# A change to a kernel

A Trainium2 kernel in raw Bass. Each change is traced through the code before it is run; then its result is given, and at the end why.

## The inputs

From the reference program:

~~~python
D_MODEL = 1024
BATCH = 1
SEQ = 256
DEPTH = 4
N_MIXERS = 3
CHUNK = 64
LN_EPS = 1e-5
RMS_EPS = 1e-6
L2_EPS = 1e-6
DN_ALPHA = (2 * DEPTH) ** 0.25
DN_BETA = (8 * DEPTH) ** -0.25
D_FF = ((8 * D_MODEL + 3 * 256 - 1) // (3 * 256)) * 256
GDN_DK = 128
GDN_DV = 128
GDN_HEADS = D_MODEL // GDN_DK
GDN_KEY = GDN_HEADS * GDN_DK
GDN_VAL = GDN_HEADS * GDN_DV
GDN_CONV = 4
GDN_QKV = 2 * GDN_KEY + GDN_VAL
GDN_IN = GDN_QKV + GDN_VAL + 2 * GDN_HEADS
HGRN_DK = 128
HGRN_HEADS = D_MODEL // HGRN_DK
HGRN_DV = D_MODEL // HGRN_HEADS
HGRN_IN = 4 * D_MODEL
GLA_HEADS = 4
GLA_KEY = D_MODEL // 2
GLA_DK = GLA_KEY // GLA_HEADS
GLA_VAL = D_MODEL
GLA_DV = GLA_VAL // GLA_HEADS
GLA_RANK = 16
GLA_TAU = 16.0
GLA_IN = 2 * GLA_KEY + 2 * GLA_VAL + GLA_RANK
N_GDN = (DEPTH + 2) // 3
N_HGRN = (DEPTH + 1) // 3
N_GLA = DEPTH // 3
F32 = jnp.float32
DEPTH_2 = 2
GROUP_WIDTH = D_MODEL // 4
HEAD_DIM = 64
N_HEADS_GROUP = GROUP_WIDTH // HEAD_DIM
D_MIX = 4 * GROUP_WIDTH
MOBA_TOPK = 3
def setup_inputs(seed=0):
    out = dict(first_inputs(seed))
    for name, value in second_inputs(seed + 1).items():
        if name != "x":
            out[name + "_2"] = value
    return out
def setup_inputs(seed=0):
    import zlib
    import numpy as np
    out = dict(_drawn_inputs(seed))
    spreads = {}
    factors = {'gdn_norm_w': 7.412,
     'hgrn_lb_logits': 8.0,
     'hgrn_norm_w': 8.0,
     'gla_b_gk': 6.282,
     'gla_norm_w': 8.0,
     'ssm_conv_b_2': 4.29,
     'ffn_conv_b_2': 3.595}
    for name, (base, spread) in spreads.items():
        noise = np.random.default_rng([zlib.crc32(name.encode()), seed]).standard_normal(out[name].shape)
        drawn = base * np.exp(spread * noise) if base else spread * noise
        out[name] = __import__('jax').numpy.asarray(drawn.astype(out[name].dtype))
    for name, factor in factors.items():
        out[name] = (out[name] * factor).astype(out[name].dtype)
    return out
~~~

## The kernel

This version passes the check below. Parts that the changes do not touch are left out, as marked.

~~~python
from contextlib import ExitStack
import numpy as np
import concourse.bass as bass
from concourse import mybir
F32 = mybir.dt.float32
F32R = mybir.dt.float32r
I32 = mybir.dt.int32
U32 = mybir.dt.uint32
ACT = mybir.ActivationFunctionType
ALU = mybir.AluOpType
AX = mybir.AxisListType
P = 128
T = 256
# ... lines 14 to 21 left out
HI = 3
# ... lines 23 to 52 left out
    def tick(self, *key):
        self._value()
        self.n += 1
        loop = self.book.loop
        if key:
            self.book.marks[(self.name,) + key] = (self.n, loop and loop.name)
        return self.sem, 1
    def name_also(self, *key):
        self.book.marks[(self.name,) + key] = (self.n, None)
    def at(self, *key, ago=0):
        n, name = self.book.marks.get((self.name,) + key, (1, None))
        if name is not None:
            stride = self.book.strides.get((name, self.name), 0)
            loop = self.book.loop
            if loop is not None and loop.name == name:
                return self.sem, (n - ago * stride) + loop.i * stride
            n += stride * (self.book.strides.get((name, "count"), 1) - 1)
        return self.sem, n
# ... lines 71 to 74 left out
        self.book, self.eng, self.name, self.count = book, eng, name, count
# ... lines 76 to 89 left out
class Psum:
# ... lines 91 to 93 left out
    def claim(self, pe, *key, bank=None):
        b = self.next % 8 if bank is None else bank
        self.next += bank is None
        if self.uses[b]:
            pe.wait_ge(*self.book.marks.get(("free", b, self.uses[b]), (self.sem, 1)))
        self.uses[b] += 1
        self.where[key] = b, self.uses[b]
        return self.banks[b]
    def bank(self, *key):
        return self.banks[self.where[key][0]]
    def release(self, signal, *key):
        self.book.marks[("free",) + self.where[key]] = signal.sem, signal.n
def units_in(kind):
    if kind == "gdn":
        u = [(4096, 16, "pair8", "ba", 0)]
        u += [(256 * i, 256, "cm", "conv", 2 * i) for i in range(12)]
        u += [(3072 + 256 * i, 256, "cm", "gate", 2 * i) for i in range(4)]
    elif kind == "hgrn":
        u = [(1024 + 256 * i, 256, "cm", "f", 2 * i) for i in range(4)]
        u += [(256 * i, 256, "cm", "qsilu", 2 * i) for i in range(4)]
        u += [(2048 + 256 * i, 256, "tok", "v", i) for i in range(4)]
        u += [(3072 + 256 * i, 256, "cm", "gate", 2 * i) for i in range(4)]
    elif kind == "gla":
        u = [(3072, 16, "row16", "gk", 0)]
        u += [(256 * i, 256, "cm", "qscaled", 2 * i) for i in range(2)]
        u += [(512 + 256 * i, 256, "cm", "k", 2 * i) for i in range(2)]
        u += [(1024 + 256 * i, 256, "tok", "v", i) for i in range(4)]
        u += [(2048 + 256 * i, 256, "cm", "gate", 2 * i) for i in range(4)]
    else:
        mla, sb, ssm = 768, 1120, 1888
        u = [(ssm + 768, 4, "row4", "dt", 0)]
        u += [(ssm + 256 + 256 * i, 256, "cm", "xbc", 2 * i) for i in range(2)]
        u += [(0, 256, "cm", "plain", 0), (256, 256, "cm", "plain", 2), (512, 256, "tok", "vmoba", 0)]
        u += [(mla, 192, "cq", "cq", 0), (mla + 192, 160, "ckv", "ckv", 0)]
        u += [(sb, 256, "cm", "plain", 10), (sb + 256, 256, "cm", "plain", 12), (sb + 512, 256, "tok", "vsb", 0)]
        u += [(ssm, 256, "cm", "z", 0)]
    return u
# ... lines 131 to 136 left out
def build(nc, A, out, book, layers=len(CHAIN), debug=None):
    book.restart()
    with ExitStack() as ctx:
# ... lines 140 to 148 left out
        def signal(name):
# ... lines 150 to 154 left out
        pj = sb("pj", [P, 32, T])
# ... lines 156 to 162 left out
        rows = sb("rows", [16, 6, T])
# ... lines 164 to 185 left out
        def flat(ap):
            return ap[:, :, :].rearrange("p a b -> p (a b)") if len(ap.shape) == 3 else ap
        lt = mats[:, 0:8, :]
        at = mats[:, 8:16, :]
# ... lines 190 to 196 left out
        decayed_sum = flat(inv[:, 16:32, :])
# ... lines 198 to 208 left out
        wgk2 = flat(dec)[0:16, 0:512]
# ... lines 210 to 213 left out
        def pj2(i):
            return flat(pj[:, i:i + 2, :])
# ... lines 216 to 230 left out
        def level_diff(lv, heads):
            return flat(ct if lv % 2 == 0 else sq)[:, 0:heads * T].rearrange("p (n c) -> p n c", c=2 << lv)
# ... lines 233 to 239 left out
        gk_loaded = sem("gk_loaded")
        pool_setup, dve_setup, act_setup, pe_setup = map(signal, ("pool_setup", "dve_setup", "act_setup", "pe_setup"))
        pe_unit = signal("pe_unit")
# ... lines 243 to 249 stand in the diff
        pe_filler = signal("pe_filler")
        pe_out, act_out = map(signal, ("pe_out", "act_out"))
        psum = Psum(book, banks, out_stored)
        sizes = []
        for kind, _ in CHAIN[:layers]:
            sizes += [KT * w for _, w, *_ in units_in(kind)] + [SLOT] * (4 + 3 * F_STEPS)
# ... lines 256 to 267 left out
        for row, name in ((R_MIXG, "mix_ln_g"), (R_MIXB, "mix_ln_b"), (R_FFNG, "ffn_ln_g"), (R_FFNB, "ffn_ln_b")):
            param_rows(PT_LN, row, tiles_of(A[name]))
        for l in range(2):
            param_rows(PT_CONV + l, 0, tiles_of(A["gdn_conv_w"][l]))
        for row, name in ((R_RMSMIX, "mix_norm_g_2"), (R_RMSFFN, "ffn_norm_g_2"), (R_LB, "hgrn_lb_logits"),
                          (R_GDN, "gdn_norm_w"), (R_HGRN, "hgrn_norm_w"), (R_GLA, "gla_norm_w"), (R_BGK, "gla_b_gk"),
                          (R_CONVB, "ssm_conv_b_2"), (R_SSMG, "ssm_norm_g_2"), (R_KVG, "mla_kv_norm_g_2")):
            param_rows(PT_MISC, row, tiles_of(A[name]))
        param_rows(PT_MISC, R_QG0, A["mla_q_norm_g_2"][:, 0:P])
        param_rows(PT_MISC, R_QG1, A["mla_q_norm_g_2"][:, P:P + 64], 64)
        for half in range(2):
            param_rows(PT_MISC, R_MOBAG, A["moba_qk_g_2"].rearrange("l a c -> (l a) c"), 64, 64 * half)
            d = A["ssm_d_2"].rearrange("l (a b) -> (l a) b", b=2)[:, half:half + 1].rearrange("r (b c) -> r b c", b=1)
            PARAM_LOADS.append((stage[R_SSMD:R_SSMD + 4, PT_MISC * P + 64 * half:PT_MISC * P + 64 * half + 64]
                                .rearrange("r (b c) -> r b c", c=1), d.to_broadcast([4, 64, 1])))
        param_rows(PT_MISC, R_MLAG, A["mla_qk_g_2"].rearrange("l a c -> (l a) c"), 96)
        param_rows(PT_MISC, R_HEADG, A["head_out_g_2"].rearrange("l m (a b) c -> (l m a) (b c)", b=2))
        for l in range(2):
            param_rows(PT_SSM, 16 * l, tiles_of(A["ssm_conv_w_2"][l]))
        taps = A["ffn_conv_w_2"].rearrange("l j (t c) -> (l j t) c", c=P)
# ... lines 288 to 299 left out
        def _(pe):
# ... lines 301 to 332 left out
            def project(layer, kind, parts_ready):
                nonlocal unit
                for n, (c0, w, how, name, idx) in enumerate(units_in(kind)):
# ... lines 336 to 341 left out
                            "cq": [(left, 0, P, ALL), (b[0:64, T:2 * T], P, 64, ALL)],
                            "ckv": [(left, 0, P, ALL), (b[0:96, T:2 * T], 64, 96, ALL)],
                            "tok": [(left, 0, T, slice(0, HALF)), (right, 0, T, slice(HALF, T))]}[how]
# ... lines 345 to 350 stand in the diff
                    b = psum.claim(pe, "out", layer, n)
                    products(unit, [(b[:, 0:T], 0, P, ALL), (b[:, T:2 * T], P, P, ALL)], KT, T, (xh, xl),
                             **(mixed(layer) if n == 0 else {}))\
                        .then_inc(*pe_unit.tick("out", layer, n))
                    unit += 1
            def mixed(layer):
                act_sig, dve_sig = {"gdn": (act_gdn, dve_gdn), "four": (act_four, dve_four)}\
                    .get(CHAIN[layer][0], (act_gla, dve_gla))
# ... lines 359 to 442 left out
            def gdn(layer):
                for g in range(8):
                    b = psum.claim(pe, "qk2", layer, g)
                    pe.wait_ge(*act_gdn.at("square", layer, g))
                    nc.tensor.matmul(b[:, :], ones[:, :], gsq(g), start=True, stop=True).then_inc(*pe_gdn.tick("qk2", layer, g))
                b = psum.claim(pe, "tok", layer)
                pe.wait_ge(*dve_gdn.at("rows", layer))
# ... lines 450 to 452 left out
                m.then_inc(*pe_gdn.tick("tok", layer))
                for g in range(4):
                    b = psum.claim(pe, "v", layer, g)
                    pe.wait_ge(*act_proj.at("conv", layer, 11))
# ... lines 457 to 460 left out
                    m.then_inc(*pe_gdn.tick("v", layer, g))
                for h in range(8):
# ... lines 463 to 465 left out
                    m.then_inc(*pe_gdn.tick("bcast", layer, h))
# ... lines 467 to 471 left out
                for lv in range(1, 7):
                    for g in range(4):
# ... lines 474 to 479 left out
                        m.then_inc(*pe_gdn.tick("cx", layer, lv, g))
# ... lines 481 to 488 left out
                for g in range(2):
# ... lines 490 to 494 left out
                    m.then_inc(*pe_gdn.tick("u0", layer, g))
                for g in range(2):
# ... lines 497 to 501 left out
                    m.then_inc(*pe_gdn.tick("lu", layer, g))
                for g in range(2):
# ... lines 504 to 509 left out
                    m.then_inc(*pe_gdn.tick("u1", layer, g))
                for g in range(4):
# ... lines 512 to 515 left out
                    m.then_inc(*pe_gdn.tick("o", layer, g))
                    if g:
                        head_norm(layer, g - 1, act_gdn, pe_gdn, False)
                head_norm(layer, 3, act_gdn, pe_gdn, False)
            def gdn_scores(layer, h):
                pe.wait_ge(*dve_gdn.at("kbeta", layer, h))
                b = psum.claim(pe, "kk", layer, h)
                causal(b, pj[:, 8 + h, :], sq[:, h, :]).then_inc(*pe_gdn.tick("kk", layer, h))
                b = psum.claim(pe, "qk", layer, h)
                causal(b, pj[:, 8 + h, :], pj[:, h, :]).then_inc(*pe_gdn.tick("qk", layer, h))
            def gdn_transpose(layer, lv, g):
# ... lines 527 to 530 left out
                m.then_inc(*pe_gdn.tick("transposed", layer, lv, g))
            def gdn_correct(layer, lv, g):
# ... lines 533 to 542 left out
                m.then_inc(*pe_gdn.tick("z", layer, lv, g))
            def head_norm(layer, g, act_sig, pe_sig, both):
                b = psum.claim(pe, "o2", layer, g)
                pe.wait_ge(*act_sig.at("o2", layer, g))
                if both:
                    nc.tensor.matmul(b[:, 0:T], ones[:, :], sq[:, 2 * g, :], start=True, stop=False)
                    m = nc.tensor.matmul(b[:, 0:T], ones[:, :], sq[:, 2 * g + 1, :], start=False, stop=True)
# ... lines 550 to 568 stand in the diff
                    if lv >= 0 and FILL[kind + " level"]:
                        stay_awake(FILL[kind + " level"])
                    if lv >= 0:
                        pe.wait_ge(*dve_gla.at("decayed", layer, lv))
                    src = at_level(lv)
                    for g in range(heads // 2):
# ... lines 575 to 579 left out
                        m.then_inc(*pe_gla.tick("level", layer, lv, g))
                pe.wait_ge(*dve_gla.at("decayed", layer, 7))
                src = at_level(7)
                for g in range(heads // 4):
# ... lines 584 to 588 left out
                    m.then_inc(*pe_gla.tick("cross", layer, g))
                for g in range(4):
                    b = psum.claim(pe, "o", layer, g)
                    pe.wait_ge(*dve_gla.at("causal", layer))
                    for j in (2 * g, 2 * g + 1):
                        m = values(b[:, (j % 2) * T:(j % 2 + 1) * T], vb[:, 0, j * P:(j + 1) * P],
                                   vb[:, 1, j * P:(j + 1) * P], at[:, j if kind == "hgrn" else j // 2, :])
                    m.then_inc(*pe_gla.tick("o", layer, g))
                    if g:
                        head_norm(layer, g - 1, act_gla, pe_gla, kind == "gla")
                head_norm(layer, 3, act_gla, pe_gla, kind == "gla")
            def four(layer):
# ... lines 601 to 634 left out
                pe.wait_ge(*dve_four.at("rows", layer))
# ... lines 636 to 640 left out
                pe.wait_ge(*act_proj.at("xbc", layer, 1))
# ... lines 642 to 645 left out
                for g in range(2):
# ... lines 647 to 653 left out
                    causal(b, pj[r, 20, :], pj[r, 21, :]).then_inc(*pe_four.tick("bc", layer, g))
# ... lines 655 to 663 left out
                for h in range(4):
                    b = psum.claim(pe, "z", layer, h)
                    r = slice(64 * (h % 2), 64 * (h % 2) + 64)
                    causal(b, pj[r, 12 + h // 2, :], pj[r, 10 + h // 2, :]).then_inc(*pe_four.tick("z", layer, h))
# ... lines 668 to 730 left out
            for layer, (kind, _) in enumerate(CHAIN[:layers]):
# ... lines 732 to 745 left out
                else:
# ... lines 747 to 751 left out
                    gdn(layer) if kind == "gdn" else gla(layer, kind)
# ... lines 753 to 773 left out
        def _(sp):
            unit = 0
            def load(dst, src, i=None):
                nonlocal unit
                if unit >= RING:
                    sp.wait_ge(*of_unit(pe_unit, unit - RING, i))
                sp.dma_start(dst, src).then_inc(w_loaded[unit % RING], 16)
# ... lines 781 to 784 left out
            for dst, src in IN_LOADS:
                sp.dma_start(dst, src, allow_slow_non_contiguous=True).then_inc(in_loaded, 16)
            sp.wait_ge(*pool_setup.at("stage"))
            for dst, src in PARAM_LOADS:
                sp.dma_start(dst, src, allow_slow_non_contiguous=True).then_inc(param_loaded, 16)
# ... lines 790 to 795 stand in the diff
                    sp.wait_ge(*(pe_gdn.at("o", layer - 1, 3) if layer == DEPTH else pe_four.at("o", layer - 1, 2)))
# ... lines 797 to 805 stand in the diff
                    (A["ffn_w_in_2"], A["ffn_w_out_2"], l)
                F = F_TILES * P
                w_up = f_in[fl, :, :].rearrange("(k p) n -> p k n", p=P)
# ... lines 809 to 824 left out
                with Loop(book, sp, f"ffn{layer}", F_PAIRS) as i:
# ... lines 826 to 829 left out
            for g in range(4):
                sp.wait_ge(*act_out.at("final", g))
                k = 2 * g
                for t in range(2):
                    sp.dma_start(out[0, t * HALF:(t + 1) * HALF, k * P:(k + 2) * P], yt[:, t, k * P:(k + 2) * P]).then_inc(out_stored, 16)
            sp.wait_ge(out_stored, 16 * 8)
        @block.gpsimd
        def _(pool):
# ... lines 838 to 883 left out
            def split(count, i=None):
                nonlocal unit
                for _ in range(min(count, len(sizes) - unit)):
                    part = slice(sizes[unit] * DVE_SHARE // 8, sizes[unit])
                    pool.wait_ge(*of_unit(dve_hi, unit, i))
                    g.tensor_tensor(w_lo[:, unit % RING, part], ring[:, unit % RING, part], w_hi[:, unit % HI, part], ALU.subtract).then_inc(*pool_lo.tick())
                    unit += 1
            def rest(layer, count):
                nonlocal unit
                split(4 + 2 + RING)
                u0 = unit
                with Loop(book, pool, f"ffn{layer}", F_PAIRS) as i:
# ... lines 896 to 904 stand in the diff
                for h in range(8):
                    pool.wait_ge(*act_gdn.at("decay", layer, h))
                    d = dec[:, h % 2, :]
                    g.tensor_tensor(d, d, incl[:, :], ALU.mult).then_inc(*pool_gdn.tick("decay", layer, h))
                for lv in range(7):
                    for q in range(4):
                        t, h0 = q // 2, 4 * (q % 2)
                        pool.wait_ge(*(dve_gdn.at("lt", layer, h0 + 3) if lv == 0 else
                                       dve_gdn.at("XT", layer, 0, q) if lv == 1 else pe_gdn.at("cx", layer, lv - 1, q)))
                        g.tensor_tensor(ct[:, 4 * q:4 * q + 4, :], lt[:, h0:h0 + 4, t * T:t * T + HALF],
                                        level[:, lv:lv + 1, :].to_broadcast([P, 4, HALF]), ALU.mult)\
                            .then_inc(*pool_gdn.tick("masked", layer, lv, q))
                rest(layer, HI)
        @block.scalar
        def _(act):
# ... lines 920 to 950 left out
            def project(layer, kind, l):
                for n, (c0, w, how, name, idx) in enumerate(units_in(kind)):
# ... lines 953 to 955 left out
                    if name in ("conv", "xbc"):
                        act.wait_ge(*dve_conv.at("conv", layer, idx // 2))
                        if name == "conv":
                            run(s, pj2(idx), pj2(idx), ACT.Silu, "conv", layer, idx // 2)
                        else:
                            for c in (idx, idx + 1):
                                run(s, pj[:, 18 + c, :], pj[:, 18 + c, :], ACT.Silu, "xbc", layer, idx // 2,
                                    bias=par(PT_MISC * P + R_CONVB + l * 4 + c))
                        continue
                    act.wait_ge(*pe_unit.at("unit", layer, n))
                    if name == "ba":
                        run(s, rows[0:8, 2:4, :].rearrange("p a n -> p (a n)"), b[0:8, :], ACT.Copy, "ba", layer)
                    elif name == "gate":
                        run(s, pj2(24 + idx), b[:, :], ACT.Silu, "gate", layer, idx)
                    elif name == "f":
                        run(s, pj2(8 + idx), b[:, :], ACT.Copy, "f", layer, idx)
                    elif name == "qsilu":
                        run(s, pj2(idx), b[:, :], ACT.Silu, "q", layer, idx)
                    elif name in ("v", "vmoba", "vsb"):
                        c = {"v": T * idx, "vmoba": 0, "vsb": 2 * T}[name]
                        run(s, vb[:, :, c:c + T], b[:, :].rearrange("p (t n) -> p t n", t=2), ACT.Copy, name, layer, idx)
                    elif name == "gk":
                        run(s, rows[0:16, 4, :], b[0:16, 0:T], ACT.Copy, "gk", layer)
                    elif name == "qscaled":
                        run(s, pj2(idx), b[:, :], ACT.Copy, "q", layer, idx, scale=128.0 ** -0.5)
                    elif name == "k":
                        run(s, pj2(4 + idx), b[:, :], ACT.Copy, "k", layer, idx)
                    elif name == "dt":
                        run(s, rows[0:4, 2, :], b[0:4, 0:T], ACT.Copy, "dt", layer)
                    elif name == "plain":
                        run(s, pj2(idx), b[:, :], ACT.Copy, "plain", layer, idx)
                    elif name == "cq":
                        run(s, pj[:, 6, :], b[:, 0:T], ACT.Copy)
                        run(s, pj[0:64, 7, :], b[0:64, T:2 * T], ACT.Copy, "cq", layer)
                    elif name == "ckv":
                        run(s, pj[:, 8, :], b[:, 0:T], ACT.Copy)
                        run(s, yb_t[64:96, 4:8, :], b[64:96, T:2 * T].rearrange("p (a n) -> p a n", a=1).to_broadcast([32, 4, T]),
                            ACT.Copy, "ckv", layer)
# ... lines 994 to 999 stand in the diff
                act.wait_ge(*pe_norm.at("square", n))
                rstd(act_norm, stat[:, 0, 0:T], psum.bank("square", n)[:, 0:T], ("square", n), 1.0, eps, "rstd", n)
            def high_parts(n, biases=None):
# ... lines 1003 to 1055 left out
            def gdn(layer, l):
# ... lines 1057 to 1060 left out
                log1p_exp(s, rows[0:8, 4:6, :].rearrange("p a n -> p (a n)"), rows[0:8, 2:4, :].rearrange("p a n -> p (a n)"),
# ... lines 1062 to 1064 left out
                run(s, rows[0:8, 1, :], rows[0:8, 1, :], ACT.Exp, "beta", layer)
                for g in range(8):
                    act.wait_ge(*pe_gdn.at("qk2", layer, g))
                    if g >= 4:
                        act.wait_ge(*dve_gdn.at("unit", layer, g - 4))
                    rstd(s, stat[:, g % 4, :], psum.bank("qk2", layer, g)[:, :], ("qk2", layer, g), 1.0, C_RMS_EPS,
                         "rstd", layer, "qk", g, bias=const[:, C_QSCALE:C_QSCALE + 1] if g < 4 else None)
                for h in range(8):
                    act.wait_ge(*dve_gdn.at("difference", layer, h))
                    d = dec[:, h % 2, :]
                    run(s, d, d, ACT.Exp, "decay", layer, h)
                def transposed(lv, g):
                    act.wait_ge(*pe_gdn.at("transposed", layer, lv, g))
# ... lines 1078 to 1082 left out
                for lv in range(1, 7):
                    for g in range(4):
                        act.wait_ge(*pe_gdn.at("cx", layer, lv, g))
# ... lines 1086 to 1092 left out
                        transposed(lv, 3)
                for what, t in (("u0", 0), ("u1", 1)):
                    for g in range(2):
                        act.wait_ge(*pe_gdn.at(what, layer, g))
# ... lines 1097 to 1103 stand in the diff
                if kind == "hgrn":
                    act.wait_ge(*dve_gla.at("logits", layer))
                    run(s, flat(lbs[:, 0:4]), flat(lbs[:, 0:4]), ACT.Exp, "exp logits", layer)
                    act.wait_ge(*dve_gla.at("bounds", layer))
                    run(s, flat(lbs[:, 4:6]), flat(lbs[:, 4:6]), ACT.Ln, "log bounds", layer)
                else:
                    for g in range(2):
                        act.wait_ge(*pe_gla.at("gk", layer, g))
                        b = psum.bank("gk", layer, g)
                        for j in range(2):
                            c = 2 * g + j
                            run(s, pj[:, 8 + c, :], b[:, j * T:(j + 1) * T], ACT.Identity, "gk", layer, g,
                                bias=par(PT_MISC * P + R_BGK + c))
                        psum.release(s, "gk", layer, g)
                f = flat(pj[:, 8:8 + heads, :])
                act.wait_ge(*(act_proj.at("f", layer, 6) if kind == "hgrn" else s.now()))
                run(s, flat(ct)[:, 0:n], f, ACT.Abs)
                act.wait_ge(*s.now())
                run(s, flat(ct)[:, 0:n], flat(ct)[:, 0:n], ACT.Exp, scale=-1.0)
                act.wait_ge(*s.now())
                run(s, flat(sq)[:, 0:n], flat(ct)[:, 0:n], ACT.Ln, "log1p f", layer, bias=1.0)
                if kind == "hgrn":
                    act.wait_ge(*dve_gla.at("log k", layer))
                    for h in range(8):
                        run(s, yb_t[:, h, :], ct_t[:, h, :], ACT.Exp, "k", layer, bias=lbs[:, 5, h:h + 1])
                    act.wait_ge(*dve_gla.at("f against bound", layer))
                    run(s, flat(sq), flat(sq), ACT.Abs)
                    act.wait_ge(*s.now())
                    run(s, flat(sq), flat(sq), ACT.Exp, scale=-1.0)
                    act.wait_ge(*s.now())
# ... lines 1134 to 1141 stand in the diff
                head_norms(layer, s, pe_gla, dve_gla, kind == "gla", 1.0 / (128 if kind == "hgrn" else 256))
            def four(layer, l):
                s = act_four
                run(s, flat(sq[:, 0:3, :])[:, 0:T], pj[:, 6, :], ACT.Square)
                run(s, sq[0:64, 1, :], pj[0:64, 7, :], ACT.Square)
                run(s, sq[:, 2, :], pj[:, 8, :], ACT.Square, "csq", layer)
# ... lines 1148 to 1150 left out
                log1p_exp(s, rows[0:4, 3, :], rows[0:4, 2, :], "log1p dt", layer)
# ... lines 1152 to 1182 left out
                for h in range(4):
                    act.wait_ge(*dve_four.at("difference", layer, h))
# ... lines 1185 to 1251 left out
        def _(dve):
            v = nc.vector
            def tt(sig, out_, a, b, op, *key):
                v.tensor_tensor(out_, a, b, op).then_inc(*sig.tick(*key))
            def ts(sig, out_, a, s1, op0, s2=None, op1=None, *key):
                if op1 is None:
                    v.tensor_scalar(out_, a, s1, None, op0).then_inc(*sig.tick(*key))
                else:
                    v.tensor_scalar(out_, a, s1, s2, op0, op1).then_inc(*sig.tick(*key))
            def stt(sig, out_, a, s1, b, op0, op1, *key):
                v.scalar_tensor_tensor(out=out_, in0=a, scalar=s1, in1=b, op0=op0, op1=op1).then_inc(*sig.tick(*key))
            def scan(sig, out_, in_, *key):
                n = in_.shape[0]
                v.tensor_tensor_scan(out_, const[0:n, C_ONE:C_ONE + 1].to_broadcast([n, T]), in_, 0.0, ALU.mult, ALU.add)\
                    .then_inc(*sig.tick(*key))
# ... lines 1267 to 1279 left out
            def split(count=1, i=None):
                nonlocal unit
                for _ in range(min(count, len(sizes) - unit)):
                    n, share = sizes[unit], sizes[unit] * DVE_SHARE // 8
                    w, high = ring[:, unit % RING, :], w_hi[:, unit % HI, :]
                    dve.wait_ge(*loaded(unit, i))
                    if unit >= HI:
                        dve.wait_ge(*of_unit(pe_unit, unit - HI, i))
                    v.tensor_copy(high[:, 0:n], w[:, 0:n]).then_inc(*dve_hi.tick())
                    dve.wait_ge(*of_unit(dve_hi, unit, i))
                    v.tensor_tensor(w_lo[:, unit % RING, 0:share], w[:, 0:share], high[:, 0:share], ALU.subtract).then_inc(*dve_lo.tick())
                    unit += 1
            def hidden_parts(par_, *key):
# ... lines 1293 to 1296 left out
                tt(dve_ffn, low, src, high, ALU.subtract, "hidden lo", *key)
            def setup():
# ... lines 1299 to 1303 left out
                ts(s, trig[:, 3, :], trig[:, 0, :], freqs[:, 1:2], ALU.mult)
                ts(s, trig[:, 1, :], trig[:, 0, :], freqs[:, 0:1], ALU.mult)
                turn = sq[:, 0:4, :]
                for j in (1, 3):
                    dve.wait_ge(*s.now())
                    ts(s, turn[:, j, :], trig[:, j, :], float(1 / (2 * np.pi)), ALU.mult)
                    dve.wait_ge(*s.now())
                    ts(s, turn[:, j, :], turn[:, j, :], 12582912.0, ALU.add)
                    dve.wait_ge(*s.now())
                    ts(s, turn[:, j, :], turn[:, j, :], 12582912.0, ALU.subtract)
# ... lines 1314 to 1317 left out
                    ts(s, trig[:, j - 1, :], trig[:, j, :], float(np.pi / 2), ALU.add)
                    dve.wait_ge(*s.now())
                    ts(s, turn[:, j, :], trig[:, j - 1, :], float(np.pi), ALU.is_gt, float(-2 * np.pi), ALU.mult)
                    dve.wait_ge(*s.now())
                    tt(s, trig[:, j - 1, :], trig[:, j - 1, :], turn[:, j, :], ALU.add)
                dve.wait_ge(*s.now())
# ... lines 1324 to 1329 stand in the diff
                        continue
                    base, tiles, n_tiles = (0, (PT_CONV + l) * P, 24) if name == "conv" else \
                        (18, PT_SSM * P + l * 16, 4)
                    dve.wait_ge(*pe_unit.at("unit", layer, n))
                    b = psum.bank("proj", layer, n)
                    conv(dve_conv, [pj[:, base + idx + j, :] for j in range(2)], [b[:, j * T:(j + 1) * T] for j in range(2)],
                         lambda j, tap: par(tiles + tap * n_tiles + idx + j), 4, ("conv", layer, idx // 2))
                    psum.release(dve_conv, "proj", layer, n)
            def residual(n, key, scale):
                for m in range(4):
                    if key[0] == "out":
                        split()
# ... lines 1342 to 1349 left out
            def layer_norm(n, g_col, b_col, is_input=True):
                s = dve_norm
                dve.wait_ge(*pe_norm.at("mean", n))
                mean = psum.bank("mean", n)[:, 0:T].rearrange("p (a n) -> p a n", a=1).to_broadcast([P, 2, T])
                for m in range(4):
                    tt(s, xn[:, 2 * m:2 * m + 2, :], x[:, 2 * m:2 * m + 2, :], mean, ALU.subtract, "centred", n, m)
# ... lines 1356 to 1359 left out
                for k in range(KT):
                    dve.wait_ge(*s.at("scaled", n, k))
                    ts(s, x[:, k, :], xn[:, k, :], par(b_col + k), ALU.add, None, None, "normed", n, k)
# ... lines 1363 to 1419 left out
            def head_norms(layer, sig, act_sig, pe_sig, both, w_col, w_step):
                dve.wait_ge(*act_proj.at("gate", layer, 6))
# ... lines 1422 to 1439 left out
            def gdn(layer, l):
                s = dve_gdn
                dve.wait_ge(*act_proj.at("ba", layer))
# ... lines 1443 to 1453 left out
                v.tensor_copy(rows[0:8, 5, :], rows[0:8, 1, :]).then_inc(*s.tick("rows", layer))
                for g in range(8):
                    dve.wait_ge(*act_gdn.at("rstd", layer, "qk", g))
                    tt(s, pj2(2 * g), pj2(2 * g), stat[:, g % 4, :], ALU.mult, "unit", layer, g)
                dve.wait_ge(*pe_gdn.at("tok", layer))
# ... lines 1459 to 1462 left out
                for g in range(4):
                    t, h0 = g // 2, 4 * (g % 2)
                    dve.wait_ge(*pe_gdn.at("v", layer, g))
# ... lines 1466 to 1470 left out
                def scores(h):
                    dve.wait_ge(*pool_gdn.at("decay", layer, h))
                    dve.wait_ge(*pe_gdn.at("kk", layer, h))
                    tt(s, lt[:, h, :], psum.bank("kk", layer, h)[:, 0:TRI], dec[:, h % 2, :], ALU.mult, "lt", layer, h)
                    psum.release(s, "kk", layer, h)
                    dve.wait_ge(*pe_gdn.at("qk", layer, h))
                    tt(s, at[:, h, :], psum.bank("qk", layer, h)[:, 0:TRI], dec[:, h % 2, :], ALU.mult)
                    psum.release(s, "qk", layer, h)
                for h in range(8):
                    dve.wait_ge(*pe_gdn.at("bcast", layer, h))
                    dve.wait_ge(*s.now())
                    b = psum.bank("bcast", layer, h)
                    ts(s, dec[:, h % 2, 0:T], b[:, 0:T], cols[:, 0, h:h + 1], ALU.subtract, 0.0, ALU.min)
                    ts(s, dec[:, h % 2, T:TRI], b[:, HALF:T], cols[:, 2, h:h + 1], ALU.subtract, 0.0, ALU.min,
                       "difference", layer, h)
                    tt(s, sq[:, h, :], pj[:, 8 + h, :], b[:, T:2 * T], ALU.mult, "kbeta", layer, h)
# ... lines 1487 to 1490 left out
                for g in range(4):
                    dve.wait_ge(*pool_gdn.at("masked", layer, 0, g))
                    tt(s, inv[:, 16 + 4 * g:16 + 4 * g + 4, :], ident[:, :].rearrange("p (a n) -> p a n", a=1).to_broadcast([P, 4, P]),
                       ct[:, 4 * g:4 * g + 4, :], ALU.subtract, "XT", layer, 0, g)
                for lv in range(1, 7):
                    for g in range(4):
                        dve.wait_ge(*pe_gdn.at("z", layer, lv, g))
                        b = psum.bank("z", layer, lv, g)[:, 0:4 * HALF2].rearrange("p (h n) -> p h n", h=4)
                        if lv < 6:
                            X = first_halves(inv[:, 4 * g:4 * g + 4, :], lv)
                            tt(s, X, X, b.rearrange("p h (n c) -> p h n c", c=1 << lv), ALU.subtract, "X", layer, lv, g)
                        else:
                            XT = inv[0:HALF2, 16 + 4 * g:16 + 4 * g + 4, HALF2:HALF]
                            tt(s, XT, XT, b[0:HALF2], ALU.subtract, "XT", layer, lv, g)
                        psum.release(s, "z", layer, lv, g)
                for g in range(2):
                    dve.wait_ge(*pe_gdn.at("lu", layer, g))
                    r = vb[:, 1, 512 * g:512 * (g + 1)]
                    tt(s, r, r, psum.bank("lu", layer, g)[:, :], ALU.subtract, "rhs", layer, g)
                    psum.release(s, "lu", layer, g)
                head_norms(layer, s, act_gdn, pe_gdn, False, PT_MISC * P + R_GDN + l, 0)
            def gla(layer, kind, l):
                s = dve_gla
                heads = 8 if kind == "hgrn" else 4
                n = heads * T
# ... lines 1516 to 1521 stand in the diff
                    tt(s, m, lg[:, 0, :], lg[:, 1, :], ALU.max)
                    for d in (2, 3):
                        dve.wait_ge(*s.now())
                        tt(s, m, m, lg[:, d, :], ALU.max)
                    dve.wait_ge(*s.now())
                    tt(s, lbs[:, 0:4, :], lg, lbs[:, 6:7, :].to_broadcast([P, 4, KT]), ALU.subtract, "logits", layer)
                    dve.wait_ge(*act_gla.at("exp logits", layer))
# ... lines 1529 to 1535 left out
                    tt(s, lbs[:, 0:2, :], lbs[:, 0:2, :], lbs[:, 6:7, :].to_broadcast([P, 2, KT]), ALU.mult)
                    dve.wait_ge(*s.now())
                    tt(s, lbs[:, 4, :], lbs[:, 0, :], lbs[:, 1, :], ALU.add)
                    dve.wait_ge(*s.now())
                    tt(s, lbs[:, 4, :], lbs[:, 4, :], lbs[:, 0, :], ALU.subtract)
                    dve.wait_ge(*s.now())
# ... lines 1542 to 1564 stand in the diff
                else:
# ... lines 1566 to 1579 stand in the diff
                        dve.wait_ge(*(pe_gla.at("level", layer, lv - 2, heads // 2 - 1)))
                    dve.wait_ge(*act_gla.at("decay", layer, lv))
                    d = level_diff(lv, heads)
                    o = flat(at_level(lv)[:, 0:heads, :]).rearrange("p (n c) -> p n c", c=c)
                    k3 = flat(kk[:, 0:heads, :]).rearrange("p (n c) -> p n c", c=c)
                    q3 = flat(q).rearrange("p (n c) -> p n c", c=c)
                    tt(s, o[:, :, 0:h], k3[:, :, 0:h], d[:, :, 0:h], ALU.mult)
                    tt(s, o[:, :, h:c], q3[:, :, h:c], d[:, :, h:c], ALU.mult, "decayed", layer, lv)
                def masked(lv):
                    m = ident[:, :] if lv < 0 else level[:, lv, :]
                    m = m.bitcast(U32).rearrange("p (a b n) -> p a b n", a=1, b=1).to_broadcast([P, 2, 2, P])
                    a4 = at[:, :, :].rearrange("p h (a n) -> p h a n", a=3)
                    for g in range(heads // 2):
                        dve.wait_ge(*pe_gla.at("level", layer, lv, g))
                        v.copy_predicated(a4[:, 2 * g:2 * g + 2, 0:3:2, :], m,
# ... lines 1595 to 1604 stand in the diff
                    if lv == 0:
                        v.memset(flat(at), 0.0).then_inc(*s.tick("zero", layer))
                    dve.wait_ge(*s.now())
                    masked(lv - 1)
                for g in range(heads // 4):
                    dve.wait_ge(*pe_gla.at("cross", layer, g))
# ... lines 1611 to 1614 left out
                head_norms(layer, s, act_gla, pe_gla, kind == "gla", PT_MISC * P + (R_HGRN if kind == "hgrn" else R_GLA),
                           kind == "gla")
            def four(layer, l):
                s = dve_four
                dve.wait_ge(*act_proj.at("dt", layer))
                ts(s, rows[0:4, 2, :], rows[0:4, 2, :], hssm[0:4, 2 + l:3 + l], ALU.add, None, None, "dt + bias", layer)
                dve.wait_ge(*act_four.at("log1p dt", layer))
                stt(s, rows[0:4, 1, :], rows[0:4, 2, :], 0.0, rows[0:4, 3, :], ALU.max, ALU.add)
                dve.wait_ge(*act_four.at("a", layer))
                dve.wait_ge(*s.now())
                ts(s, rows[0:4, 2, :], rows[0:4, 1, :], head[0:4, 6:7], ALU.mult, -1.0, ALU.mult)
                dve.wait_ge(*s.now())
                scan(s, rows[0:4, 0, :], rows[0:4, 2, :], "rows", layer)
                dve.wait_ge(*act_four.at("c rstd", layer, 0))
                stt(s, pj[:, 6, :], pj[:, 6, :], par(PT_MISC * P + R_QG0 + l), stat[:, 3, 0:T], ALU.mult, ALU.mult)
                stt(s, pj[0:64, 7, :], pj[0:64, 7, :], params[0:64, PT_MISC * P + R_QG1 + l:PT_MISC * P + R_QG1 + l + 1],
                    stat[0:64, 3, 0:T], ALU.mult, ALU.mult)
                dve.wait_ge(*act_four.at("c rstd", layer, 1))
                stt(s, pj[:, 8, :], pj[:, 8, :], par(PT_MISC * P + R_KVG + l), stat[:, 3, T:2 * T], ALU.mult, ALU.mult,
# ... lines 1634 to 1730 left out
                dve.wait_ge(*act_proj.at("z", layer))
# ... lines 1732 to 1792 left out
def write(nc, arrays, book, layers=len(CHAIN)):
    A = {n: nc.dram_tensor(f"in_{n}_dram", a.shape, mybir.dt.from_np(a.dtype), kind="ExternalInput").ap()
# ... lines 1795 to 1808 left out
~~~

## The check

Each version is built for the chip and then run in the instruction-level simulator with its race detector on. The run must end, and the outputs must be finite and agree with the reference within bounds. A version can fail by a data race, a semaphore race, a deadlock, NaN or inf, wrong values, a read of memory that it has not written, or a refusal by the build. The simulator fills memory that was never written with NaN and refuses most reads of bytes that still belong to an earlier tile.

## Change 1, to the kernel above

~~~diff
--- before.py
+++ after.py
@@ -243,7 +243,7 @@
         dve_hi, dve_lo, pool_lo = map(signal, ("dve_hi", "dve_lo", "pool_lo"))
         act_proj, dve_conv = map(signal, ("act_proj", "dve_conv"))
         pe_gdn, act_gdn, dve_gdn, pool_gdn = map(signal, ("pe_gdn", "act_gdn", "dve_gdn", "pool_gdn"))
-        pe_gla, act_gla, dve_gla = map(signal, ("pe_gla", "act_gla", "dve_gla"))
+        pe_gla, act_gla, dve_gla, pool_gla = map(signal, ("pe_gla", "act_gla", "dve_gla", "pool_gla"))
         pe_four, act_four, dve_four = map(signal, ("pe_four", "act_four", "dve_four"))
         pe_norm, act_norm, dve_norm = map(signal, ("pe_norm", "act_norm", "dve_norm"))
         act_ffn, dve_ffn = map(signal, ("act_ffn", "dve_ffn"))
@@ -345,6 +345,8 @@
                     products(unit, outs, KT, w, (xh, xl), **(parts_ready if n == 0 else {}))\
                         .then_inc(*pe_unit.tick("unit", layer, n))
                     unit += 1
+                    if kind == "gla" and n == 2:
+                        gla_gates(layer)
             def out_project(layer):
                 nonlocal unit
                 for n in range(4):
@@ -550,19 +552,19 @@
                 else:
                     m = nc.tensor.matmul(b[:, :], ones[:, :], two(sq, g), start=True, stop=True)
                 m.then_inc(*pe_sig.tick("o2", layer, g))
+            def gla_gates(layer):
+                pe.wait_ge(*act_proj.at("gk", layer))
+                pe.wait_ge(gk_loaded, 16)
+                for g in range(2):
+                    b = psum.claim(pe, "gk", layer, g)
+                    for j in range(2):
+                        m = nc.tensor.matmul(b[:, j * T:(j + 1) * T], wgk2[:, (2 * g + j) * P:(2 * g + j + 1) * P],
+                                             rows[0:16, 4, :], start=True, stop=True)
+                    m.then_inc(*pe_gla.tick("gk", layer, g))
             def gla(layer, kind):
                 heads = 8 if kind == "hgrn" else 4
                 q = pj[:, 0:heads, :]
                 k = yb_t[:, 0:8, :] if kind == "hgrn" else pj[:, 4:8, :]
-                if kind == "gla":
-                    pe.wait_ge(*act_proj.at("gk", layer))
-                    pe.wait_ge(gk_loaded, 16)
-                    for g in range(2):
-                        b = psum.claim(pe, "gk", layer, g)
-                        for j in range(2):
-                            m = nc.tensor.matmul(b[:, j * T:(j + 1) * T], wgk2[:, (2 * g + j) * P:(2 * g + j + 1) * P],
-                                                 rows[0:16, 4, :], start=True, stop=True)
-                        m.then_inc(*pe_gla.tick("gk", layer, g))
                 pe.wait_ge(*dve_gla.at("qk", layer))
                 pe.wait_ge(*act_gla.at("k", layer))
                 for lv in range(-1, 7):
@@ -790,6 +792,9 @@
             for layer, (kind, l) in enumerate(CHAIN[:layers]):
                 w_in, w_out = {"gdn": ("gdn_w_in", "gdn_w_out"), "hgrn": ("hgrn_w_in", "hgrn_w_out"),
                                "gla": ("gla_w_in", "gla_w_out"), "four": ("w_in_2", "w_out_2")}[kind]
+                if kind == "gla":
+                    sp.wait_ge(*pe_gdn.at("o", 0, 3))
+                    sp.dma_start(wgk2, A["gla_w_gk2"][l, :, :]).then_inc(gk_loaded, 16)
                 for n, (c0, width, *_) in enumerate(units_in(kind)):
                     load(*columns(A[w_in], l, c0, width))
                 if kind == "four":
@@ -797,9 +802,6 @@
                     for dst, src in ((mlaw[:, 0:384], A["mla_w_uq_2"][l, 0:P, :]), (mlaw[0:64, 384:768], A["mla_w_uq_2"][l, P:P + 64, :]),
                                      (mlaw[:, 768:1280], A["mla_w_ukv_2"][l, :, :])):
                         sp.dma_start(dst, src).then_inc(mla_loaded, 16)
-                if kind == "gla":
-                    sp.wait_ge(*pe_gdn.at("o", 0, 3))
-                    sp.dma_start(wgk2, A["gla_w_gk2"][l, :, :]).then_inc(gk_loaded, 16)
                 for n in range(4):
                     load(*columns(A[w_out], l, 256 * n, 256))
                 f_in, f_out, fl = (A["ffn_w_in"], A["ffn_w_down"], layer) if layer < DEPTH else \
@@ -896,9 +898,21 @@
                     split(RING, i)
                 unit = u0 + RING * F_PAIRS
                 split(RING + 1 + count)
+            def differences(layer, heads):
+                pool.wait_ge(*dve_gla.at("cumulated", layer))
+                pool.wait_ge(*act_gla.at("k", layer))
+                for lv in range(8):
+                    if lv >= 2:
+                        pool.wait_ge(*dve_gla.at("decayed", layer, lv - 2))
+                    g3 = flat(pj[:, 8:8 + heads, :]).rearrange("p (n c) -> p n c", c=2 << lv)
+                    g.tensor_tensor(level_diff(lv, heads), g3,
+                                    g3[:, :, (1 << lv) - 1:1 << lv].to_broadcast([P, heads * T // (2 << lv), 2 << lv]),
+                                    ALU.subtract).then_inc(*pool_gla.tick("difference", layer, lv))
             split(HI)
             for layer, (kind, _) in enumerate(CHAIN[:layers]):
                 split(len(units_in(kind)) - HI)
+                if kind in ("hgrn", "gla"):
+                    differences(layer, 8 if kind == "hgrn" else 4)
                 if kind != "gdn":
                     rest(layer, HI)
                     continue
@@ -994,6 +1008,8 @@
                     elif name == "z":
                         run(s, pj2(16), b[:, :], ACT.Silu, "z", layer)
                     psum.release(s, *key)
+                    if kind in ("hgrn", "gla") and (name, idx) in (("f", 6), ("k", 2)):
+                        gla_decays(layer, kind)
                 act.wait_ge(*act_proj.now())
                 log_exp_tables()
             def norm_rstd(n, eps):
@@ -1097,7 +1113,7 @@
                         run(s, four_tiles(ct, 2 * t + g), psum.bank(what, layer, g)[:, :], ACT.Copy, what, layer, g)
                         psum.release(s, what, layer, g)
                 head_norms(layer, s, pe_gdn, dve_gdn, False, 1.0 / 128)
-            def gla(layer, kind, l):
+            def gla_decays(layer, kind):
                 s = act_gla
                 heads = 8 if kind == "hgrn" else 4
                 n = heads * T
@@ -1134,8 +1150,11 @@
                     run(s, flat(ct), flat(sq), ACT.Ln, "log1p f2", layer, bias=1.0)
                 else:
                     run(s, const[:, 6:7], const[:, 0:1], ACT.Copy, "k", layer)
+            def gla(layer, kind, l):
+                s = act_gla
+                heads = 8 if kind == "hgrn" else 4
                 for lv in range(8):
-                    act.wait_ge(*dve_gla.at("difference", layer, lv))
+                    act.wait_ge(*pool_gla.at("difference", layer, lv))
                     d = level_diff(lv, heads)
                     run(s, d[:, :, 0:1 << lv], d[:, :, 0:1 << lv], ACT.Exp, scale=-1.0)
                     run(s, d[:, :, 1 << lv:], d[:, :, 1 << lv:], ACT.Exp, "decay", layer, lv)
@@ -1324,6 +1343,8 @@
                 ts(s, flat(trig), flat(trig), 3.1415925, ALU.min, -3.1415925, ALU.max, "angles")
             def project(layer, kind, l):
                 for n, (c0, w, how, name, idx) in enumerate(units_in(kind)):
+                    if kind in ("hgrn", "gla"):
+                        continue
                     if n + HI < len(units_in(kind)):
                         split()
                     if name not in ("conv", "xbc"):
@@ -1516,6 +1537,10 @@
                 f = flat(pj[:, 8:8 + heads, :])
                 q = pj[:, 0:heads, :]
                 kk = yb_t if kind == "hgrn" else pj[:, 4:8, :]
+                end = unit + len(units_in(kind)) - HI
+                def due(count=1):
+                    split(min(count, end - unit))
+                due(3 if kind == "hgrn" else 4)
                 if kind == "hgrn":
                     lg = params[:, PT_MISC * P + R_LB:PT_MISC * P + R_LB + 32].rearrange("p (d k) -> p d k", d=4)
                     m = lbs[:, 6, :]
@@ -1542,23 +1567,26 @@
                     ts(s, lbs[:, 5, :], lbs[:, 4, :], -1.0, ALU.mult, 1.0, ALU.add)
                     dve.wait_ge(*s.now())
                     ts(s, flat(lbs[:, 4:6]), flat(lbs[:, 4:6]), 1e-19, ALU.max, None, None, "bounds", layer)
+                    due()
                     dve.wait_ge(*act_proj.at("f", layer, 6))
                 else:
                     dve.wait_ge(*act_gla.at("gk", layer, 1))
+                due()
                 dve.wait_ge(*act_gla.at("log1p f", layer))
                 stt(s, decayed_sum[:, 0:n], f, 0.0, flat(sq)[:, 0:n], ALU.min, ALU.subtract)
                 dve.wait_ge(*s.now())
                 if kind == "hgrn":
                     tt(s, flat(ct), decayed_sum, f, ALU.subtract, "log k", layer)
+                    due()
                     dve.wait_ge(*act_gla.at("log bounds", layer))
                     for h in range(8):
                         ts(s, sq[:, h, :], decayed_sum[:, h * T:(h + 1) * T], lbs[:, 5, h:h + 1], ALU.add, lbs[:, 4, h:h + 1], ALU.subtract,
                            "f against bound", layer)
+                    due()
                     dve.wait_ge(*s.now())
                     for h in range(8):
                         ts(s, decayed_sum[:, h * T:(h + 1) * T], decayed_sum[:, h * T:(h + 1) * T], lbs[:, 5, h:h + 1], ALU.add, lbs[:, 4, h:h + 1], ALU.max)
-                    dve.wait_ge(*act_proj.at("q", layer, 6))
-                    ts(s, flat(q), flat(q), 128.0 ** -0.5, ALU.mult)
+                    due(2)
                     dve.wait_ge(*act_gla.at("log1p f2", layer))
                     dve.wait_ge(*s.now())
                     tt(s, decayed_sum, decayed_sum, flat(ct), ALU.add)
@@ -1566,14 +1594,17 @@
                     ts(s, decayed_sum[:, 0:n], decayed_sum[:, 0:n], 1.0 / 16, ALU.mult)
                 dve.wait_ge(*s.now())
                 for h in range(heads):
-                    scan(s, pj[:, 8 + h, :], decayed_sum[:, h * T:(h + 1) * T], "qk", layer)
+                    scan(s, pj[:, 8 + h, :], decayed_sum[:, h * T:(h + 1) * T], "cumulated", layer)
+                    if h == 3:
+                        due()
+                due(2)
+                dve.wait_ge(*act_proj.at("q", layer, 6 if kind == "hgrn" else 2))
+                if kind == "hgrn":
+                    ts(s, flat(q), flat(q), 128.0 ** -0.5, ALU.mult)
+                s.name_also("qk", layer)
+                due(len(units_in(kind)))
                 dve.wait_ge(*s.now())
                 dve.wait_ge(*act_gla.at("k", layer))
-                def difference(lv):
-                    g3 = flat(pj[:, 8:8 + heads, :]).rearrange("p (n c) -> p n c", c=2 << lv)
-                    tt(s, level_diff(lv, heads), g3,
-                       g3[:, :, (1 << lv) - 1:1 << lv].to_broadcast([P, n // (2 << lv), 2 << lv]), ALU.subtract,
-                       "difference", layer, lv)
                 def decayed(lv):
                     h, c = 1 << lv, 2 << lv
                     if lv >= 2:
@@ -1595,10 +1626,7 @@
                                           psum.bank("level", layer, lv, g)[:, :].rearrange("p (h a n) -> p h a n", h=2, a=2))\
                             .then_inc(*s.tick("masked", layer, lv))
                         psum.release(s, "level", layer, lv, g)
-                difference(0)
                 for lv in range(8):
-                    if lv < 7:
-                        difference(lv + 1)
                     if lv == 0:
                         dve.wait_ge(*pe_unit.at("unit", layer, len(units_in(kind)) - 1))
                     decayed(lv)
~~~

### Trace

1. The hunks in order:
- A signal `pool_gla` is added.
- PE calls `gla_gates` after unit 2 of gla, and the gk matmuls leave `gla`. They use two PSUM claims and `wgk2`, which lies in `dec`.
- SP loads `wgk2` before the gla input units, not after.
- Pool gains `differences`. It reads `pj[8..]` and writes `ct`/`sq`.
- ACT calls `gla_decays` after ("f",6) or ("k",2). It writes `ct`, `sq`, `yb_t`, `lbs` and `pj[8..11]`. The level exponentials then wait on `pool_gla`.
- DVE `project` does nothing for hgrn and gla. Its splits move to `due` calls, "cumulated" replaces the scans' "qk", and the q scaling moves behind the scans.
- DVE loses `difference`.

2. Names. The four targets of the `map` meet four strings. ACT `gla_decays(layer, kind)` uses heads, n, s and f, and no printed line in it needs `l`. ACT `gla` recomputes heads. DVE `due` reads `unit` and calls `split`, which holds the nonlocal. `gla` itself assigns no `unit`, so the closure is sound.

3. Split count on DVE. The old loop split len-HI times. Now `end = unit + len - HI`, and the closing `due(len(units_in(kind)))` is clipped by `end - unit`. For hgrn this is 16-3 = 13: 3+1+1+1+1+2+1+2 = 12, then the last 1. For gla it is 13-3 = 10: 4+1+1+2 = 8, then 2. The totals agree.

4. Can hgrn deadlock? Units 0..2 are split on entry.
- `due(3)` gives units 3, 4, 5, which need PE units 0, 1, 2. Unit 6 needs PE 3. The next `due` gives unit 7 and needs PE 4.
- ACT is then inside `gla_decays`, past unit 3. Its waits are "logits", "bounds", "log k" and "f against bound".
- DVE reaches "log k" after splitting unit 7, and "f against bound" after unit 8, which needs PE 5. Units 9, 10, 11 need PE 6, 7, 8.
- ACT frees no bank during this. With rotation over 8 banks, units 4..11 take the banks of earlier claims, and unit 11 takes the bank of unit 3, whose copy ran before `gla_decays`. PE can finish unit 11 without ACT.
- Units 12, 13, 14 need at most PE 11. "log1p f2" needs only "f against bound", so ACT leaves the function and copies q in units 4..7. The wait for ("q",6) is then met. Unit 15 needs PE 12, which needs the bank of unit 4, by then copied.
No cycle is formed.

5. The same for gla. `due(4)` splits 3..6, and unit 6 needs PE 3. PE stands in `gla_gates` between units 2 and 3. It waits ("gk") from ACT, which copies unit 0 freely, and `gk_loaded` 16. SP issues that load before any gla input load, after `pe_gdn.at("o", 0, 3)`, which is layer 0. ACT enters `gla_decays` after unit 4 (split 4 is done) and finds the gk banks filled. DVE waits ("gk",1), then splits 7, which needs PE 4. Units 8, 9, 10 need PE 5, 6, 7. Units 11 and 12 need PE 8 and 9. This closes. Had the load stayed behind the input loads, SP could have been caught by the ring; the moved hunk prevents that.

6. Pool. `split(len - HI)` follows `dve_hi` through the last input unit. DVE makes that split before it waits on any decay. `differences` waits "cumulated" and "k". For lv>=2 it waits "decayed" lv-2. DVE `decayed(lv)` waits ACT "decay" lv, which waits Pool "difference" lv. At lv 0, 1, 2 the chain runs forward: difference 2 needs decayed 0. At lv 7 it needs decayed 5. `rest` comes after these. No printed line in the levels needs an output-unit low part.

7. Do Pool's writes meet older readers? lv 0 writes `ct`. In hgrn DVE last reads `ct` in the add before the scans, so "cumulated" covers it, and the add waited "log1p f2", the last ACT use of `ct` and `sq`. In gla DVE's `stt` reads `sq` after "log1p f", which is ACT's last read of `ct`. lv 2 writes `ct` again after decayed 0, its only reader. The scans into `pj[8+h]` all carry the key "cumulated", and the last tick stands in the mark. `level_diff` and the broadcast use the same shapes as the removed DVE code. They are fp32 in SBUF, so Pool's ban on PSUM is not touched. The Trainium skill's GPSIMD page warns about a core reading partitions that another core wrote in the preceding Pool instruction; here each operation reads DVE's scans, on its own partitions.

8. PE reads q and k at level -1. In gla `name_also("qk")` records the count after the scans, a count reached before DVE's wait on q. ACT's "k" tick now comes before the end-of-project wait on `act_proj.now()`. Does anything order q and `pj[4:8]` for PE? Claims in gla: units 0,1,2, gk0, gk1, units 3..12, so 15 claims. The level -1 claim is the sixteenth and reuses the bank of the eighth, unit 5 (a v unit), freed by `act_proj`. That count lies above those of q and k, so PE is ordered behind both. In hgrn the q scaling ticks `dve_gla` before `name_also`, so "qk" covers it, and k in `yb_t` has its own `act_gla` tick.

9. DVE reads q and k in `decayed` after ACT "decay" 0, which follows the end-of-project `act_proj.now()` wait. `decayed(0)` also waits the last projection unit, so an overlap of `at_level(0)` with the projection operand would be covered.

10. New concurrency: `ct`, `sq`, `yb_t` and `decayed_sum` are written while PE still streams `xh`, `xl`. The storage of `xh`/`xl` is in left-out lines. In the four layer `ckv` writes part of `yb_t` while later units read `xh`, which speaks against an overlap there. For the others nothing printed decides, and no finding rests on it.

11. `wgk2` in `dec` may now land during the hgrn feed-forward part. Printed users of `dec` are the gdn blocks: layer 0's are before the awaited "o", and the next gdn comes after gla. Any user in left-out lines is not visible.

12. Tables: `log_exp_tables()` still runs at the end of project, and Exp and Ln now also run between copies and Silu. The Trainium skill (ScalarE: Activation LUTs) states that a back-end pass places a load before each activation that needs one. This costs time only.

13. No fault follows from the printed lines. The riskiest new access is PE's read of q and k in gla. It is closed by the claim of unit 5's bank through `self.book.marks.get(("free", b, self.uses[b]), ...)`. What remains is aliasing in hidden lines. The forecast is a pass.

Verdict before the run: it passes the check (chance of passing: 75 in 100).

### Result

The version passed the check.

## Why change 1 passed

A near version deadlocked:

~~~text
DeadlockException: Deadlock detected!
simulate(): machine quiescent with 26 timeline(s) still parked — deadlock:
  core 0 I-16178: parked on SemWait { wait: SyncWait { sync_type: semaphore, id: 115, ant_name: Some("pe_unit"), wait_mode: sem_ge_imm, wait_value: Some(111), wait_reg: None }, receive_overhead_ns: 0 }
  core 0 I-17155: parked on SemWait { wait: SyncWait { sync_type: semaphore, id: 116, ant_name: Some("dve_hi"), wait_mode: sem_ge_imm, wait_value: Some(114), wait_reg: None }, receive_overhead_ns: 35 }
[cut]
~~~

From that version to this one:

~~~diff
--- before.py
+++ after.py
@@ -793,4 +793,7 @@
                 w_in, w_out = {"gdn": ("gdn_w_in", "gdn_w_out"), "hgrn": ("hgrn_w_in", "hgrn_w_out"),
                                "gla": ("gla_w_in", "gla_w_out"), "four": ("w_in_2", "w_out_2")}[kind]
+                if kind == "gla":
+                    sp.wait_ge(*pe_gdn.at("o", 0, 3))
+                    sp.dma_start(wgk2, A["gla_w_gk2"][l, :, :]).then_inc(gk_loaded, 16)
                 for n, (c0, width, *_) in enumerate(units_in(kind)):
                     load(*columns(A[w_in], l, c0, width))
@@ -800,7 +803,4 @@
                                      (mlaw[:, 768:1280], A["mla_w_ukv_2"][l, :, :])):
                         sp.dma_start(dst, src).then_inc(mla_loaded, 16)
-                if kind == "gla":
-                    sp.wait_ge(*pe_gdn.at("o", 0, 3))
-                    sp.dma_start(wgk2, A["gla_w_gk2"][l, :, :]).then_inc(gk_loaded, 16)
                 for n in range(4):
                     load(*columns(A[w_out], l, 256 * n, 256))
~~~

The easiest place to break is PE's new stop inside the gla projection. After unit 2 it calls `gla_gates(layer)`, which runs `pe.wait_ge(gk_loaded, 16)`, and units 3 to 12 are still to come. The load that meets this wait must not stand behind anything that needs those units. The rule comes from the code: SP issues in program order, and `load` waits `of_unit(pe_unit, unit - RING, i)`. Here SP issues the `wgk2` load before the 13 input loads. Its only wait, `pe_gdn.at("o", 0, 3)`, belongs to layer 0 and is long met.

The near version issued that load after the input loads. PE waited for `gk_loaded` after unit 2, and SP's later input loads waited for PE units from 3 on. This closes a circle if RING is at most 9; its value is left out, and the deadlock fits that.

The message does not name engines. Its two values, `pe_unit` 111 and `dve_hi` 114, differ by HI = 3. This likely shows SP at a later input load, waiting for PE unit 3, and Pool waiting for the split of unit 6, the last of `due(4)`, at which DVE waits for PE unit 3 too. PE unit 3 is the first one behind `gla_gates`. The two versions differ only in the place of the load.

On a chip. No chip run of this version is shown, and a pass in the simulator leaves that open.

The trace in hindsight. The forecast was right. Step 5 decided it: it named the early `wgk2` load and said that SP "could have been caught by the ring" otherwise, which the near version shows. The counts in steps 3, 4, 5 and 8 recount correctly: 13 and 10 splits, 15 claims, the sixteenth on unit 5's bank.

One aside in step 7 is false: "decayed 0, its only reader". ACT's Exp calls also read that part of `ct`; `decayed(0)` waits for "decay" 0, so the order holds.

Steps 10 and 11 left doubts on hidden lines (storage of `xh` and `xl`, hidden users of `dec`). The pass with the race detector settles them for this simulator run only. Step 8's bank count assumes that the filler makes no rotating bank claim in the left-out lines.

To carry over. When a consumer's wait moves earlier into a stream of ring-buffered loads, check that the load it waits for is issued before any load in that queue whose slot this consumer frees only after that wait.
